# A change to a kernel

A Trainium2 kernel in raw Bass. Each change is traced through the code before it is run; then its result is given, and at the end why.

## The inputs

From the reference program:

~~~python
D_MODEL = 2048
BATCH = 1
SEQ = 256
DEPTH = 1
N_MIXERS = 4
Q_BLOCK = 128
EPS = 1e-6
FOX_HEADS = 16
FOX_HEAD_DIM = D_MODEL // FOX_HEADS
LRU_WIDTH = 2688
LRU_BLOCKS = 16
LRU_BLOCK_DIM = LRU_WIDTH // LRU_BLOCKS
CONV_WIDTH = 4
LRU_C = 8.0
SB_HEADS = 16
SB_HEAD_DIM = D_MODEL // SB_HEADS
MLSTM_HEADS = 4
MLSTM_QK_DIM = D_MODEL // 2 // MLSTM_HEADS
MLSTM_V_DIM = D_MODEL // MLSTM_HEADS
MLSTM_CHUNK = 64
MLSTM_M_INIT = -1e30
D_FF = 4 * D_MODEL
N_ATT_HEADS = 8
HEAD_DIM = 128
ATT_WIDTH = N_ATT_HEADS * HEAD_DIM
MOBA_BLOCK = 256
MOBA_TOPK = 3
Q_CHUNK = 128
N_SGU_GROUPS = 8
SGU_GROUP_DIM = 128
SGU_WIDTH = N_SGU_GROUPS * SGU_GROUP_DIM
SGU_CHUNK = 128
IN_SPLITS = (ATT_WIDTH, ATT_WIDTH, ATT_WIDTH, ATT_WIDTH,
             SGU_WIDTH, SGU_WIDTH, SGU_WIDTH,
             D_MODEL, D_MODEL)
IN_WIDTH = 4 * ATT_WIDTH + 3 * SGU_WIDTH + 2 * D_MODEL
NEG_INF = -1e30
_drawn_inputs = setup_inputs
def setup_inputs(seed=0):
    out = dict(first_inputs(seed))
    for name, value in second_inputs(seed + 1).items():
        if name != "x":
            out[name + "_2"] = value
    return out
def setup_inputs(seed=0):
    import zlib
    import numpy as np
    out = dict(_drawn_inputs(seed))
    spreads = {}
    factors = {'norm_g_2': 8.0,
     'q_norm_g_2': 25.024,
     'k_norm_g_2': 26.042,
     'sgu_norm_g_2': 27.012,
     'b_spatial_2': 4.703}
    for name, (base, spread) in spreads.items():
        noise = np.random.default_rng([zlib.crc32(name.encode()), seed]).standard_normal(out[name].shape)
        drawn = base * np.exp(spread * noise) if base else spread * noise
        out[name] = __import__('jax').numpy.asarray(drawn.astype(out[name].dtype))
    for name, factor in factors.items():
        out[name] = (out[name] * factor).astype(out[name].dtype)
    return out
~~~

## The kernel

This version passes the check below. Parts that the changes do not touch are left out, as marked.

~~~python
from contextlib import ExitStack
import concourse.bass as bass
from concourse import mybir
ALU = mybir.AluOpType
ACT = mybir.ActivationFunctionType
AX = mybir.AxisListType
F32 = mybir.dt.float32
F32R = mybir.dt.float32r
P = 128
TOK = 256
NT = TOK // P
D = 2048
KT = D // P
FOX_HEADS = 16
MOBA_HEADS = 8
FF_GROUPS = 4
CHUNK = 1024
RING = 4
TILE_CHUNKS = 2
GROUP_CHUNKS = 8
GROUP_COLS = 512
EPS = 1e-6
SCALE = float(P) ** -0.5
NEG = -1e30
GELU_CUBE = 0.044715
GELU_SCALE = 0.7978845608028654
CLOCK_STEPS = (10, 12, 24)
CLOCK_STEPS_FIRST = 14
PHASES = [("fox_v", 32), ("fox_qk", 64), ("fox_out", 32), ("mlp", 256), ("qkv", 64), ("sgu_uz", 48),
          ("gates", 64), ("proj_b", 16), ("proj_a", 16), ("out", 32)]
FIRST = {}
for _name, _n in PHASES:
    FIRST[_name] = sum(n for m, n in PHASES[:len(FIRST)])
N_CHUNKS = sum(n for _, n in PHASES)
TILES_BEFORE = {"fox_qk": 0, "mlp": 32, "sgu_uz": 96, "gates": 120, "proj_b": 152, "proj_a": 168}
GROUPS_BEFORE = {"fox_v": 0, "fox_out": 4, "mlp": 8, "qkv": 24, "out": 32}
def one(ap, index):
    if isinstance(index, int):
        return ap[:, index, :]
    return ap[:, bass.ds(index, 1), :].rearrange("p a n -> p (a n)")
def build(nc, stream, x, fox_w_f, fox_b_f, norm_rows, norm_cols, w_spatial, b_spatial, head_cols, out):
    fox_scratch = nc.dram_tensor("cum_rows", (FOX_HEADS, TOK), F32, kind="Internal").ap()
    with ExitStack() as ctx:
        def sb(name, shape, dt=F32):
            return ctx.enter_context(nc.sbuf_tensor(name, shape, dt))
        def sem(name):
            return ctx.enter_context(nc.semaphore(name))
# ... lines 48 to 50 left out
        res = sb("res", [P, NT, D])
# ... lines 52 to 123 left out
        bank = [ctx.enter_context(nc.psum_tensor(f"bank{n}", [P, 512], F32)) for n in range(8)]
# ... lines 125 to 130 left out
        def turn_bank(norm, j):
            return bank[(6, 7, 4, 5)[j % 4] if norm == 1 else 6 + j % 2]
# ... lines 133 to 169 left out
        res_added = sem("res_added")
# ... lines 171 to 253 left out
        def _(sp):
            def load(c, slot):
                sp.dma_start(raw[:, slot, :],
                             stream[bass.ds(c, 1), :, :].rearrange("a p n -> p (a n)")
                             if not isinstance(c, int) else stream[c, :, :]).then_inc(raw_landed[slot], 16)
            x_rows = x[0].rearrange("(t p) n -> p t n", p=P)
            for slot in range(RING):
# ... lines 261 to 274 left out
        def _(pe):
            def tile_chunk_halves(c, slot, dst, k0, x_both, first, last, before={}):
                pe.wait_ge(lo_ready, c + 1)
                for k in range(8):
                    if k in before:
                        before[k]()
                    w = slice(k * P, (k + 1) * P)
                    pe.matmul(dst[:, :], w_hi[:, slot, w], x_both[:, k0 + k, :], start=first and k == 0,
                              stop=False)
                    mm = pe.matmul(dst[:, 0:TOK], w_lo[:, slot, w], x_both[:, k0 + k, 0:TOK], start=False,
                                   stop=last and k == 7)
                mm.then_inc(chunk_done, 1)
            def tile_chunk(c, slot, dst, k0, x_hi, x_lo, first, last):
                pe.wait_ge(lo_ready, c + 1)
                for k in range(8):
                    w = slice(k * P, (k + 1) * P)
                    parts = ((w_hi, x_hi), (w_hi, x_lo), (w_lo, x_hi))
                    for n, (wt, xt) in enumerate(parts):
                        mm = pe.matmul(dst[:, 0:TOK], wt[:, slot, w], xt[:, k0 + k, :],
                                       start=first and k == 0 and n == 0, stop=last and k == 7 and n == 2)
                mm.then_inc(chunk_done, 1)
            def feature_tile(c, slot, taken, b, halves=True):
                pe.wait_ge(tile_taken[b], taken + 1)
                for half in range(TILE_CHUNKS):
                    if halves:
                        tile_chunk_halves(c + half, slot + half, tile_sum[b], 8 * half, h_both, half == 0,
                                          half == 1)
                    else:
                        tile_chunk(c + half, slot + half, tile_sum[b], 8 * half, h_hi, h_lo, half == 0, half == 1)
            def group_chunk(c, slot, j, dst, x_hi, x_lo):
# ... lines 305 to 309 left out
                for k, t in steps:
                    w = slice(k * GROUP_COLS, (k + 1) * GROUP_COLS)
                    tt = slice(t * P, (t + 1) * P)
                    parts = ((x_hi, w_hi), (x_lo, w_hi), (x_hi, w_lo))
                    for n, (xt, wt) in enumerate(parts):
                        mm = pe.matmul(dst[t][:, :], xt[:, 2 * j + k, tt], wt[:, slot, w],
                                       start=j == 0 and k == 0 and n == 0, stop=last and k == 1 and n == 2)
                    if last and k == 1 and t == 0:
                        mm.then_inc(half_group_done, 1)
                mm.then_inc(chunk_done, 1)
            def group_pair(c, taken, x_hi, x_lo, before={}, after={}):
                for g in range(2):
                    pe.wait_ge(group_taken[g], taken + 1)
                    for j in range(GROUP_CHUNKS):
                        if g == 0 and j in before:
                            before[j]()
                        group_chunk(c + (g * GROUP_CHUNKS + j), j % RING, j, group_bank[g], x_hi, x_lo)
                        if g == 0 and j in after:
                            after[j]()
            def keep_clock(n):
                for _ in range(n):
                    pe.transpose(tile_sum[1][:, 0:P], ident[:, :], ident[:, :])
            def turn_norm(norm, j):
                n = 8 * norm + j
                if norm == 0:
                    pe.wait_ge(x_in[j // 2], 16)
                else:
                    pe.wait_ge(res_added, 16 * (norm - 1) + 2 * j + 2)
                if norm != 1 and n >= 2:
                    pe.wait_ge(h_ready, n - 1)
                if norm == 1 and j == 2:
                    pe.wait_ge(group_taken[1], 5)
                if norm == 1 and j >= 4:
                    pe.wait_ge(h_ready, n - 3)
                for k in range(2):
                    for t in range(NT):
                        to = k * TOK + t * P
                        f0 = j * 256 + k * P
                        mm = pe.transpose(turn_bank(norm, j)[:, to:to + P], res[:, t, f0:f0 + P], ident[:, :])
                mm.then_inc(xt_done, 1)
            def norm_before(norm):
                ahead = 2 if norm == 1 else 1
                def first():
                    keep_clock(CLOCK_STEPS[norm])
                    for j in range(ahead + 1):
                        turn_norm(norm, j)
                    if norm == 0:
                        keep_clock(CLOCK_STEPS_FIRST)
                    pe.wait_ge(h_ready, 8 * norm + 1)
                def later(j):
                    def run():
                        if j + ahead < 8:
                            turn_norm(norm, j + ahead)
                        pe.wait_ge(h_ready, 8 * norm + j + 1)
                    return run
                return {0: first, **{j: later(j) for j in range(1, 8)}}
            def scores(n):
                pe.wait_ge(q_ready, n + 1)
                pe.wait_ge(k_ready, n + 1)
                pe.matmul(score[:, 0:P], q_head[:, 0:P], k_head[:, 0:P], start=True, stop=True)
                pe.matmul(score[:, P:384], q_head[:, P:TOK], k_head[:, :], start=True,
                          stop=True).then_inc(s_done, 1)
            def turn_probs(n):
                pe.wait_ge(prob_ready, 2 * n + 2)
                for b in range(3):
                    mm = pe.transpose(turned[:, b * P:(b + 1) * P], prob[:, b * P:(b + 1) * P], ident[:, :])
                mm.then_inc(t_done, 1)
            def weigh_values(n):
                pe.wait_ge(probT_ready, n + 1)
                pe.wait_ge(v_head_ready, n + 1)
                if not isinstance(n, int) or n >= 1:
                    pe.wait_ge(att_ready, n)
                pe.matmul(pv_sum[:, 0:TOK], v_head[:, 0, :], probT[:, 0:TOK], start=True, stop=False)
                pe.matmul(pv_sum[:, P:TOK], v_head[:, 1, :], probT[:, TOK:384], start=False,
                          stop=True).then_inc(pv_done, 1)
# ... lines 385 to 392 left out
            def rows_of_rstd(norm):
                pe.wait_ge(diag_ready, norm)
                for t in range(NT):
                    mm = pe.matmul(score[:, t * P:(t + 1) * P], ones[:, :], rstd_diag[:, t, :],
                                   start=True, stop=True)
                mm.then_inc(rows_done, 1)
            def turn_gates():
                pe.wait_ge(f_rows_ready, 1)
                for t in range(NT):
                    mm = pe.transpose(turned[:, 256 + 16 * t:272 + 16 * t], f_rows[:, t * P:(t + 1) * P],
                                      ident[0:FOX_HEADS, 0:FOX_HEADS])
                mm.then_inc(f_turned, 1)
# ... lines 405 to 414 left out
            def fox_head(h, heads_before):
                c = FIRST["fox_qk"] + h * 4
                feature_tile(c, 0, h, 0)
                if heads_before >= 2:
                    turn_probs(h - 2)
                if heads_before >= 1:
                    scores(h - 1)
                feature_tile(c + 2, 2, h, 1)
                if heads_before >= 2:
                    weigh_values(h - 2)
# ... lines 425 to 428 left out
            def heads_in(j):
                return lambda: pe.wait_ge(att_ready, 2 * j + 2)
            def tail(*steps):
                def run():
                    for step, n in steps:
                        step(n)
                return run
# ... lines 436 to 439 left out
            def mlp_group(g, start):
                c = FIRST["mlp"] + g * 64
                with pe.Fori(start, 8) as i:
                    for b in range(2):
                        feature_tile(c + (i * 4 + 2 * b), 2 * b, g * 8 + (i + 16), b)
                def hidden_in(j):
                    return lambda: pe.wait_ge(ff_ready, g * 16 + (2 * j + 2))
                with pe.Fori(0, 2) as i:
                    group_pair(c + (i * 16 + 32), g * 2 + (i + 4), a_hi, a_lo,
                               before={j: hidden_in(j) for j in range(8)})
# ... lines 450 to 496 left out
                def lap(i, after={}):
                    for s in range(4):
                        pe.wait_ge(tile_taken[s % 2], i * 2 + (TILES_BEFORE[name] // 2 + s // 2 + 1))
                        tile_chunk(FIRST[name] + (i * 4 + s), s, tile_sum[s % 2], k0, a_hi, a_lo, True, True)
                        if s in after:
                            after[s]()
# ... lines 503 to 513 left out
            def merged_in(j):
                return lambda: pe.wait_ge(merged_ready, 2 * j + 2)
# ... lines 516 to 518 left out
        def _(act):
            def split(c, slot, lap):
                act.wait_ge(chunk_done, c + 1)
                act.wait_ge(raw_landed[slot], lap * 16 + 16)
                nc.scalar.activation(w_hi[:, slot, :], raw[:, slot, :], ACT.Copy).then_inc(hi_ready, 1)
            def splits(c, lap, slots):
                for s in slots:
                    split(c + s, s, lap)
            def norm_block(norm, j):
                n = 8 * norm + j
                act.wait_ge(xt_done, n + 1)
                for k in range(2):
                    kt = 2 * j + k
                    nc.scalar.activation(h_hi[:, kt, :], turn_bank(norm, j)[:, k * TOK:(k + 1) * TOK], ACT.Copy,
                                         scale=cols[:, norm, kt:kt + 1]).then_inc(xt_hi, 1)
            def exps(n):
                act.wait_ge(max_ready, n * 2 + 2)
                nc.scalar.activation(prob[:, 0:P], logit[:, 0:P], ACT.Exp, bias=neg_max[:, 0:1],
                                     accum_out=row_sum[:, 0:1]).then_inc(exp_ready, 1)
                nc.scalar.activation(prob[:, P:384], logit[:, P:384], ACT.Exp, bias=neg_max[:, 1:2],
                                     accum_out=row_sum[:, 1:2]).then_inc(exp_ready, 1)
            def keep_probT(n):
                act.wait_ge(t_done, n + 1)
                nc.scalar.activation(probT[:, :], turned[:, 0:384], ACT.Copy).then_inc(probT_ready, 1)
            def fox_att_hi(n):
                act.wait_ge(pv_done, n + 1)
                nc.scalar.activation(one(a_hi, n), pv_sum[:, 0:TOK], ACT.Copy).then_inc(att_hi, 1)
# ... lines 546 to 552 left out
            def res_square(norm, n):
                b, t = n // 2, n % 2
                if norm > 0:
                    act.wait_ge(res_added, 16 * (norm - 1) + 4 * b + 4)
                if n > 0:
                    act.wait_ge(sumsq_ready, 8 * norm + n)
                nc.scalar.activation(junk, res[:, t, b * GROUP_COLS:(b + 1) * GROUP_COLS], ACT.Square,
                                     accum_out=sq_sum[:, t, b:b + 1]).then_inc(sumsq_ready, 1)
            def first_split(s):
                act.wait_ge(raw_landed[s], 16)
                nc.scalar.activation(w_hi[:, s, :], raw[:, s, :], ACT.Copy).then_inc(hi_ready, 1)
# ... lines 564 to 610 left out
            def group_squares(c, g, n, sums, done):
                act.wait_ge(half_group_done, 4 + n + 1)
                for t in range(NT):
                    if t == 1:
                        act.wait_ge(chunk_done, c + GROUP_CHUNKS)
                    if t == 1:
                        act.wait_ge(done, 2 * n + 1)
                    elif n >= 1:
                        act.wait_ge(done, 2 * n)
                    nc.scalar.activation(junk, group_bank[g][t][:, :], ACT.Square,
                                         accum_out=sums[:, t, n:n + 1]).then_inc(done, 1)
# ... lines 622 to 641 left out
            def mlp_tiles(g, i):
                c = FIRST["mlp"] + g * 64
                lap = g * 16 + (FIRST["mlp"] // RING + 1)
                for b in range(2):
                    tile = g * 16 + (i * 2 + b)
                    c_b = c + (i * 4 + 2 * b)
                    split(c_b, 2 * b, lap + i)
                    act.wait_ge(relu2_ready, tile + 1)
                    nc.scalar.activation(one(a_hi, i * 2 + b), relu2[b], ACT.Copy).then_inc(ff_hi, 1)
                    split(c_b + 1, 2 * b + 1, lap + i)
            def mlp_group(g, start, last):
                c = FIRST["mlp"] + g * 64
# ... lines 654 to 660 left out
                for n in range(4):
                    for j in range(7):
                        k = 32 + 8 * n + j
                        split(c + k, j % RING, (c + k) // RING + 1)
                    for t in range(NT):
                        act.wait_ge(ff_sum_ready, 24 + 2 * n + t + 1)
                        if 2 * n + t > 0:
                            act.wait_ge(ff_sq, 2 * n + t)
                        nc.scalar.activation(junk, group_sum[:, t, n * GROUP_COLS:(n + 1) * GROUP_COLS],
                                             ACT.Square, accum_out=sq_sum[:, t, n:n + 1]).then_inc(ff_sq, 1)
                    k = 32 + 8 * n + 7
                    split(c + k, 3, (c + k) // RING + 1)
            mlp_tiles(0, 0)
            mlp_group(0, 1, False)
            with act.Fori(1, FF_GROUPS - 1) as g:
                mlp_group(g, 0, False)
            mlp_group(FF_GROUPS - 1, 0, True)
            c = FIRST["qkv"]
            norm_block(2, 0)
            norm_block(2, 1)
            for n in range(2):
                for j in range(8):
                    k = 8 * n + j
                    if n == 0 and j + 2 < 8:
                        norm_block(2, j + 2)
                    split(c + k, j % RING, (c + k) // RING + 1)
                    if n == 0 and 2 <= j < 6:
                        res_square(2, 2 * (j - 2))
                        res_square(2, 2 * (j - 2) + 1)
                act.wait_ge(rstd_ready, 3)
                for t in range(NT):
                    m = 2 * n + t
                    cols_n = slice(n * GROUP_COLS, (n + 1) * GROUP_COLS)
                    nc.scalar.activation(vb[:, t, cols_n], group_bank[n][t][:, :], ACT.Copy,
                                         scale=rstd[:, t:t + 1]).then_inc(vb_x, 1)
                    if m >= 2:
                        act.wait_ge(vb_sums, m - 1)
                    nc.scalar.activation(gelu_a[:, t, :], group_bank[n][t][:, :], ACT.Square,
                                         scale=rstd[:, t:t + 1]).then_inc(vb_sq1, 1)
                act.wait_ge(vb_sq1, 2 * n + 2)
                act.sem_inc(group_taken[n], 1)
                for t in range(NT):
                    m = 2 * n + t
                    act.wait_ge(vb_cube, m + 1)
                    nc.scalar.activation(gelu_a[:, t, :], gelu_b[:, t, :], ACT.Tanh,
                                         scale=GELU_SCALE).then_inc(vb_tanh, 1)
                for t in range(NT):
                    m = 2 * n + t
                    act.wait_ge(vb_gelu, m + 1)
                    nc.scalar.activation(gelu_a[:, t, :], vb[:, t, n * GROUP_COLS:(n + 1) * GROUP_COLS],
                                         ACT.Square).then_inc(vb_sq2, 1)
            with act.Fori(1, 4) as i:
                for g in range(2):
                    c_g = FIRST["qkv"] + (i * 16 + 8 * g)
                    lap = i * 4 + (FIRST["qkv"] // RING + 1 + 2 * g)
                    splits(c_g, lap, range(RING))
                    splits(c_g + 4, lap + 1, range(RING))
                    for t in range(NT):
                        m = i * 4 + (2 * g + t - 4)
                        act.wait_ge(qkv_sums, m + 1)
                        nc.scalar.activation(gelu_a[:, t, :], group_bank[g][t][:, :], ACT.Square,
                                             scale=rstd[:, t:t + 1]).then_inc(qkv_sq, 1)
            def uz_chunks(base, i, b):
                return (FIRST["sgu_uz"] + base * 16 + (i * 4 + 2 * b),
                        i + (FIRST["sgu_uz"] // RING + base * 4 + 1))
            act.wait_ge(qkv_sums, 14)
            with act.Fori(0, 4) as i:
                for b in range(2):
                    g = i * 2 + b
                    c, lap = uz_chunks(0, i, b)
                    split(c, 2 * b, lap)
                    act.wait_ge(uz_scaled, g + 1)
                    nc.scalar.activation(uz_a[b], uz_x[b], ACT.Square).then_inc(uz_sq, 1)
                    split(c + 1, 2 * b + 1, lap)
                    act.wait_ge(uz_cube, g + 1)
                    nc.scalar.activation(uz_b[b], uz_a[b], ACT.Tanh, scale=GELU_SCALE).then_inc(uz_tanh, 1)
            with act.Fori(0, 4) as i:
                for b in range(2):
                    g = i * 2 + b
                    c, lap = uz_chunks(1, i, b)
                    split(c, 2 * b, lap)
                    act.wait_ge(uz_scaled, g + 9)
                    nc.scalar.activation(uz_a[b], uz_x[b], ACT.Tanh, scale=0.5).then_inc(zb_tanh, 1)
# ... lines 744 to 754 left out
            def moba_att_hi(n):
                act.wait_ge(att_f_ready, n - 15)
                nc.scalar.activation(one(a_hi, n - FOX_HEADS), att_f[:, :], ACT.Copy).then_inc(att_hi, 1)
            def gate_head(h, first):
                n = h + FOX_HEADS
                def gate_tile(u, within=None):
                    c = FIRST["gates"] + h * 8 + 2 * u
                    s = (2 * u) % RING
                    lap = h * 2 + (FIRST["gates"] // RING + 1 + u // 2)
                    split(c, s, lap)
                    if within is not None:
                        within(n)
                    split(c + 1, s + 1, lap)
                    act.wait_ge(gate_scaled, h * 4 + (u + 1))
                    nc.scalar.activation(one(gate, h * 4 + u), one(gate, h * 4 + u), ACT.Tanh,
                                         scale=0.5).then_inc(gate_ready, 1)
# ... lines 771 to 799 left out
        def _(dve):
            def rest(c, slot):
                dve.wait_ge(hi_ready, c + (RING + 1))
                nc.vector.tensor_tensor(w_lo[:, slot, :], raw[:, slot, :], w_hi[:, slot, :].bitcast(F32),
                                        ALU.subtract).then_inc(lo_ready, 1)
            def rests(c, slots):
                for s in slots:
                    rest(c + s, s)
            def norm_block(norm, j):
                n = 8 * norm + j
                dve.wait_ge(xt_hi, 2 * n + 2)
                for k in range(2):
                    kt = 2 * j + k
                    ins = nc.vector.scalar_tensor_tensor(
                        out=h_lo[:, kt, :], in0=turn_bank(norm, j)[:, k * TOK:(k + 1) * TOK],
                        scalar=cols[:, norm, kt:kt + 1], in1=h_hi[:, kt, :].bitcast(F32),
                        op0=ALU.mult, op1=ALU.subtract)
                ins.then_inc(h_ready, 1)
            def soften(n, add):
                dve.wait_ge(s_done, n + 1)
                nc.vector.tensor_tensor(logit[:, :], score[:, 0:384], add[:, :], ALU.add).then_inc(logit_ready, 1)
                dve.wait_ge(logit_ready, n + 1)
                nc.vector.tensor_reduce(neg_max[:, 0:1], logit[:, 0:P], AX.X, ALU.max,
                                        negate=True).then_inc(max_ready, 1)
                nc.vector.tensor_reduce(neg_max[:, 1:2], logit[:, P:384], AX.X, ALU.max,
                                        negate=True).then_inc(max_ready, 1)
            def normalise(n):
                dve.wait_ge(exp_ready, n * 2 + 2)
                nc.vector.reciprocal(row_inv[:, :], row_sum[:, :]).then_inc(inv_ready, 1)
                dve.wait_ge(inv_ready, n + 1)
                nc.vector.tensor_scalar(prob[:, 0:P], prob[:, 0:P], row_inv[:, 0:1], None,
                                        ALU.mult).then_inc(prob_ready, 1)
                nc.vector.tensor_scalar(prob[:, P:384], prob[:, P:384], row_inv[:, 1:2], None,
                                        ALU.mult).then_inc(prob_ready, 1)
            def fox_att_lo(n):
                dve.wait_ge(att_hi, n + 1)
                nc.vector.tensor_tensor(one(a_lo, n), pv_sum[:, 0:TOK], one(a_hi, n).bitcast(F32),
                                        ALU.subtract).then_inc(att_ready, 1)
            def add_halves(dst, bank_rows):
                return nc.vector.tensor_reduce(dst, bank_rows[:, :].rearrange("p (s t) -> p t s", s=2), AX.X,
                                               ALU.add)
            for s in (*tile_taken, *group_taken):
                dve.sem_inc(s, 1)
            def first_rest(s):
                dve.wait_ge(hi_ready, s + 1)
                nc.vector.tensor_tensor(w_lo[:, s, :], raw[:, s, :], w_hi[:, s, :].bitcast(F32),
                                        ALU.subtract).then_inc(lo_ready, 1)
            def scale_of_rows(norm):
                dve.wait_ge(sumsq_ready, 8 * norm + 8)
                nc.vector.tensor_reduce(sq_all[:, :], sq_sum[:, :, :], AX.X, ALU.add).then_inc(mean_ready, 1)
            def diagonal(norm):
                dve.wait_ge(rstd_ready, norm)
                for t in range(NT):
                    ins = nc.vector.tensor_scalar(rstd_diag[:, t, :], ident[:, :], rstd[:, t:t + 1], None, ALU.mult)
                ins.then_inc(diag_ready, 1 if norm == 1 else 2)
            def keep_rows(n):
                dve.wait_ge(rows_done, n)
                nc.vector.tensor_copy(rstd_rows[:, :], score[:, 0:TOK]).then_inc(rows_ready, 1)
            def keep_v(n):
                g = n % 2
                dve.wait_ge(chunk_done, FIRST["fox_v"] + 8 * (n + 1))
                cols_n = slice(n * GROUP_COLS, (n + 1) * GROUP_COLS)
                for t in range(NT):
                    nc.vector.tensor_scalar(fox_v[:, t, cols_n], group_bank[g][t][:, :], rstd[:, t:t + 1], None,
                                            ALU.mult).then_inc(v_ready, 1)
                dve.wait_ge(v_ready, 2 * n + 2)
                dve.sem_inc(group_taken[g], 1)
# ... lines 867 to 896 left out
            for t in range(NT):
                nc.vector.scalar_tensor_tensor(out=f_z[:, t, :], in0=turned[:, 256 + 16 * t:272 + 16 * t],
                                               scalar=rstd[:, t:t + 1], in1=b_f[:, t, :], op0=ALU.mult,
                                               op1=ALU.add).then_inc(f_z_ready, 1)
            dve.wait_ge(f_z_ready, 2)
            nc.vector.scalar_tensor_tensor(out=f_abs, in0=f_z, scalar=-1.0, in1=f_z, op0=ALU.mult,
# ... lines 903 to 917 left out
            def fox_head(h, heads_before):
# ... lines 919 to 938 left out
                if heads_before >= 1:
                    normalise(h - 1)
                rest(c + 3, 3)
                if heads_before >= 2:
                    fox_att_lo(h - 2)
# ... lines 944 to 948 left out
            def total_squares():
                nc.vector.tensor_reduce(sq_all[:, :], sq_sum[:, :, :], AX.X, ALU.add).then_inc(post_mean, 1)
            c = FIRST["fox_out"]
            for n in range(4):
                for j in range(8):
                    if j == 7:
                        cols_n = slice(n * GROUP_COLS, (n + 1) * GROUP_COLS)
                        dve.wait_ge(rowg_in, 16)
                        for t in range(NT):
                            dve.wait_ge(group_sq, 2 * n + t + 1)
                            if n == 3 and t == 1:
                                total_squares()
                            nc.vector.tensor_tensor(group_sum[:, t, cols_n], group_bank[n % 2][t][:, :],
                                                    rowg[:, cols_n], ALU.mult).then_inc(group_gained, 1)
                        dve.wait_ge(group_gained, 2 * n + 2)
                        dve.sem_inc(group_taken[n % 2], 1)
                    if 8 * n + j < 31:
                        rest(c + 8 * n + j, j % RING)
                    if n == 0 and j == 1:
                        dve.wait_ge(bias_ready, 16)
                        soften(15, bias)
                    if n == 0 and j == 2:
                        normalise(15)
                    if n == 0 and j == 3:
                        fox_att_lo(14)
                    if n == 0 and j == 5:
                        fox_att_lo(15)
            def add_block(norm, j):
                cols_j = slice(j * 256, (j + 1) * 256)
                for t in range(NT):
                    nc.vector.scalar_tensor_tensor(out=res[:, t, cols_j], in0=group_sum[:, t, cols_j],
                                                   scalar=post_rstd[:, t:t + 1], in1=res[:, t, cols_j],
                                                   op0=ALU.mult, op1=ALU.add).then_inc(res_added, 1)
            dve.wait_ge(post_ready, 1)
            for j in range(3):
                add_block(1, j)
            for j in range(8):
                norm_block(1, j)
                if j == 1:
                    rest(c + 31, 3)
                if j + 3 < 8:
                    add_block(1, j + 3)
            def mlp_tiles(g, i):
                c = FIRST["mlp"] + g * 64
                for b in range(2):
                    tile = g * 16 + (i * 2 + b)
                    kt = i * 2 + b
                    c_b = c + (i * 4 + 2 * b)
                    rest(c_b, 2 * b)
                    dve.wait_ge(chunk_done, c_b + 2)
                    add_halves(hidden[b], tile_sum[b]).then_inc(hidden_summed, 1)
                    dve.wait_ge(hidden_summed, tile + 1)
                    dve.sem_inc(tile_taken[b], 1)
                    nc.vector.scalar_tensor_tensor(out=relu2[b], in0=hidden[b], scalar=0.0, in1=hidden[b],
                                                   op0=ALU.max, op1=ALU.mult).then_inc(relu2_ready, 1)
                    dve.wait_ge(ff_hi, tile + 1)
                    nc.vector.tensor_tensor(one(a_lo, kt), relu2[b], one(a_hi, kt).bitcast(F32),
                                            ALU.subtract).then_inc(ff_ready, 1)
                    rest(c_b + 1, 2 * b + 1)
            def mlp_group(g, start, last):
                c = FIRST["mlp"] + g * 64
                with dve.Fori(start, 8) as i:
                    mlp_tiles(g, i)
                if start == 1:
                    scale_of_rows(1)
                    dve.wait_ge(rstd_ready, 2)
                    nc.vector.tensor_tensor(rstd_sq[:, :], rstd[:, :], rstd[:, :],
# ... lines 1016 to 1018 left out
                def add_group(n, b):
                    for t in range(NT):
                        if t == 0:
                            dve.wait_ge(half_group_done, g * 4 + (n + 9))
                        else:
                            dve.wait_ge(chunk_done, c + (n * 8 + 40))
                        dst = group_sum[:, t, bass.ds(n * GROUP_COLS, GROUP_COLS)]
                        nc.vector.scalar_tensor_tensor(out=dst, in0=group_bank[b][t][:, :],
                                                       scalar=rstd_sq[:, t:t + 1], in1=dst, op0=ALU.mult,
                                                       op1=ALU.add).then_inc(ff_sum_ready, 1)
                    dve.wait_ge(ff_sum_ready, g * 8 + (n * 2 + 2))
                    dve.sem_inc(group_taken[b], 1)
# ... lines 1031 to 1037 left out
                for n in range(4):
                    cols_n = slice(n * GROUP_COLS, (n + 1) * GROUP_COLS)
                    rests(c + 32 + 8 * n, range(RING))
                    rests(c + 36 + 8 * n, range(RING - 1))
                    add_group(n, n % 2)
                    if n < 3:
                        rest(c + 39 + 8 * n, 3)
                    dve.wait_ge(rowg_in, 32)
                    for t in range(NT):
                        dve.wait_ge(ff_sq, 2 * n + t + 1)
                        if n == 3 and t == 1:
                            total_squares()
                        nc.vector.tensor_tensor(group_sum[:, t, cols_n], group_sum[:, t, cols_n],
                                                rowg[:, cols_n], ALU.mult).then_inc(group_gained, 1)
            mlp_tiles(0, 0)
            mlp_group(0, 1, False)
            with dve.Fori(1, FF_GROUPS - 1) as g:
                mlp_group(g, 0, False)
            mlp_group(FF_GROUPS - 1, 0, True)
            dve.wait_ge(group_gained, 16)
            dve.wait_ge(post_ready, 2)
            add_block(2, 0)
            add_block(2, 1)
            norm_block(2, 0)
            rest(FIRST["qkv"] - 1, 3)
            add_block(2, 2)
            norm_block(2, 1)
            add_block(2, 3)
            c = FIRST["qkv"]
            for n in range(2):
                for j in range(8):
                    if n == 0 and j + 2 < 8:
                        norm_block(2, j + 2)
                        if j < 4:
                            add_block(2, j + 4)
                    rest(c + 8 * n + j, j % RING)
                if n == 0:
                    scale_of_rows(2)
                    diagonal(3)
                cols_n = slice(n * GROUP_COLS, (n + 1) * GROUP_COLS)
                for t in range(NT):
                    m = 2 * n + t
                    dve.wait_ge(vb_sq1, m + 1)
                    nc.vector.tensor_scalar(gelu_b[:, t, :], gelu_a[:, t, :], GELU_CUBE, 1.0, ALU.mult,
                                            ALU.add).then_inc(vb_step, 1)
                    dve.wait_ge(vb_step, m + 1)
                    nc.vector.tensor_tensor(gelu_b[:, t, :], gelu_b[:, t, :], vb[:, t, cols_n],
                                            ALU.mult).then_inc(vb_cube, 1)
                for t in range(NT):
                    m = 2 * n + t
                    dve.wait_ge(vb_tanh, m + 1)
                    nc.vector.scalar_tensor_tensor(out=vb[:, t, cols_n], in0=gelu_a[:, t, :], scalar=1.0,
                                                   in1=vb[:, t, cols_n], op0=ALU.add,
                                                   op1=ALU.mult).then_inc(vb_gelu, 1)
                for t in range(NT):
                    m = 2 * n + t
                    dve.wait_ge(vb_sq2, m + 1)
                    nc.vector.tensor_reduce(vb_sq[:, t, 4 * n:4 * n + 4],
                                            gelu_a[:, t, :].rearrange("p (h d) -> p h d", h=4), AX.X,
                                            ALU.add).then_inc(vb_sums, 1)
            keep_rows(2)
            dve.wait_ge(vb_sums, 4)
            dve.sem_inc(qkv_sums, 2)
            with dve.Fori(1, 4) as i:
                for g in range(2):
                    c_g = FIRST["qkv"] + (i * 16 + 8 * g)
                    rests(c_g, range(RING))
                    rests(c_g + 4, range(RING))
                    for t in range(NT):
                        m = i * 4 + (2 * g + t - 4)
                        dve.wait_ge(qkv_sq, m + 1)
                        nc.vector.tensor_scalar(qkv[:, t, bass.ds(i * 1024 + (g * 512 - 1024), GROUP_COLS)],
                                                group_bank[g][t][:, :], rstd[:, t:t + 1], None,
                                                ALU.mult).then_inc(qkv_in, 1)
                        nc.vector.tensor_reduce(head_sq[:, t, bass.ds(i * 8 + (4 * g - 8), 4)],
                                                gelu_a[:, t, :].rearrange("p (h d) -> p h d", h=4), AX.X,
                                                ALU.add).then_inc(qkv_sums, 1)
                    dve.wait_ge(qkv_in, i * 4 + (2 * g + 2 - 4))
                    dve.sem_inc(group_taken[g], 1)
# ... lines 1117 to 1130 left out
            with dve.Fori(0, 4) as i:
                for b in range(2):
# ... lines 1133 to 1136 left out
                    dve.wait_ge(uz_sq, g + 1)
                    nc.vector.tensor_scalar(uz_b[b], uz_a[b], GELU_CUBE, 1.0, ALU.mult, ALU.add).then_inc(uz_step, 1)
                    dve.wait_ge(uz_step, g + 1)
                    nc.vector.tensor_tensor(uz_a[b], uz_b[b], uz_x[b], ALU.mult).then_inc(uz_cube, 1)
                    rest(c + 1, 2 * b + 1)
                    dve.wait_ge(uz_tanh, g + 1)
                    nc.vector.scalar_tensor_tensor(out=one(u_gelu, g), in0=uz_b[b], scalar=1.0,
                                                   in1=uz_x[b], op0=ALU.add, op1=ALU.mult).then_inc(u_ready, 1)
            dve.wait_ge(scale_made, 2)
            dve.wait_ge(sgu_in, 32)
            with dve.Fori(0, 4) as i:
                for b in range(2):
# ... lines 1149 to 1151 left out
                    for t in range(NT):
                        nc.vector.scalar_tensor_tensor(out=mixed[:, t * P:(t + 1) * P],
                                                       in0=mix_bank[b][:, t * P:(t + 1) * P], scalar=hscale[:, 2:3],
                                                       in1=one(b_s, g), op0=ALU.mult,
                                                       op1=ALU.add).then_inc(mixed_ready, 1)
                    rest(c, 2 * b)
                    scale_tile(b, c, g + 8)
# ... lines 1159 to 1162 left out
                    nc.vector.scalar_tensor_tensor(out=uz_b[b], in0=uz_a[b], scalar=1.0, in1=uz_x[b],
                                                   op0=ALU.add, op1=ALU.mult).then_inc(zb_silu, 1)
                    dve.wait_ge(zb_silu, g + 1)
                    dve.wait_ge(mixed_u, g + 1)
# ... lines 1167 to 1171 left out
            with dve.Fori(0, 4) as i:
                for b in range(2):
# ... lines 1174 to 1178 left out
                    nc.vector.scalar_tensor_tensor(out=one(za_silu, g), in0=uz_a[b], scalar=1.0,
                                                   in1=uz_x[b], op0=ALU.add, op1=ALU.mult).then_inc(za_ready, 1)
                    rest(c + 1, 2 * b + 1)
            def moba_gated(n):
                dve.wait_ge(pv_done, n + 1)
                nc.vector.scalar_tensor_tensor(out=att_f[:, :], in0=pv_sum[:, 0:TOK], scalar=0.5,
                                               in1=one(za_silu, n - FOX_HEADS), op0=ALU.mult,
                                               op1=ALU.mult).then_inc(att_f_ready, 1)
            def moba_att_lo(n):
                dve.wait_ge(att_hi, n + 1)
                dve.wait_ge(att_f_ready, n - 15)
                nc.vector.tensor_tensor(one(a_lo, n - FOX_HEADS), att_f[:, :],
                                        one(a_hi, n - FOX_HEADS).bitcast(F32),
                                        ALU.subtract).then_inc(att_ready, 1)
# ... lines 1193 to 1224 left out
            def merge_tile(f, s):
                c = FIRST["proj_b"] + f
                dve.wait_ge(chunk_done, c + 1)
                nc.vector.scalar_tensor_tensor(out=one(merge_b, f), in0=one(gate, f + 16), scalar=1.0,
                                               in1=tile_sum[s % 2][:, 0:TOK], op0=ALU.add,
                                               op1=ALU.mult).then_inc(mb_ready, 1)
                dve.wait_ge(mb_ready, f + 1)
                dve.sem_inc(tile_taken[s % 2], 1)
                rest(c, s)
# ... lines 1234 to 1242 left out
            with dve.Fori(0, 4) as i:
                for s in range(4):
# ... lines 1245 to 1252 left out
                    nc.vector.tensor_tensor(merge_s[s % 2], merge_t[s % 2], one(merge_b, f),
                                            ALU.add).then_inc(merged_f, 1)
                    rest(c, s)
                    dve.wait_ge(merged_hi, f + 1)
# ... lines 1257 to 1260 left out
            for n in range(4):
# ... lines 1262 to 1265 left out
                for t in range(NT):
# ... lines 1267 to 1270 left out
                    nc.vector.tensor_tensor(group_sum[:, t, cols_n], group_bank[n % 2][t][:, :],
                                            res[:, t, cols_n], ALU.add).then_inc(out_ready, 1)
                dve.wait_ge(out_ready, 2 * n + 2)
                dve.sem_inc(group_taken[n % 2], 1)
        @block.gpsimd
        def _(pool):
# ... lines 1277 to 1284 left out
            def pow_norm(dst, n, var, ready):
                nc.gpsimd.tensor_scalar(mean_sq[:, :], sq_all[:, :], 1.0 / D, EPS, ALU.mult,
                                        ALU.add).then_inc(var, 1)
                pool.wait_ge(var, n)
                nc.gpsimd.tensor_tensor(dst[:, :], mean_sq[:, :], half_neg[:, 0:2], ALU.pow).then_inc(ready, 1)
# ... lines 1290 to 1316 left out
            def stage_fox(h, first):
# ... lines 1318 to 1321 left out
                nc.gpsimd.tensor_tensor(bias[:, 0:P], rows[:, 0:P], c0.broadcast_to([P, P]),
                                        ALU.add).then_inc(bias_step, 1)
                nc.gpsimd.tensor_tensor(bias[:, P:384], rows, c1.broadcast_to([P, TOK]),
                                        ALU.add).then_inc(bias_step, 1)
                pool.wait_ge(bias_step, h * 2 + 2)
                nc.gpsimd.tensor_tensor(bias[:, :], bias[:, :], mask[:, :], ALU.add).then_inc(bias_ready, 1)
                if not first:
                    pool.wait_ge(pv_done, h)
# ... lines 1330 to 1334 left out
            pow_norm(post_rstd, 1, post_var, post_ready)
            pool.wait_ge(res_added, 16)
            nc.gpsimd.memset(wide[:, 0:NT * D], 0.0).then_inc(zeroed, 1)
            pool.wait_ge(mean_ready, 2)
# ... lines 1339 to 1350 left out
            nc.gpsimd.tensor_scalar(vb_sq[:, :, :], vb_sq[:, :, :], 0.25 / P, EPS, ALU.mult,
                                    ALU.add).then_inc(hvar, 1)
            pool.wait_ge(hvar, 1)
            nc.gpsimd.tensor_tensor(vb_rstd[:, :, :].rearrange("p t h -> p (t h)"),
# ... lines 1355 to 1357 left out
            def rows_by_head(dst, src, r, h):
                for t in range(NT):
                    s = src[:, t, bass.ds(h * P, P)]
                    c = r[:, t, bass.ds(h, 1)].broadcast_to([P, P])
                    ins = nc.gpsimd.tensor_tensor(dst[:, t, :], s, c, ALU.mult)
                return ins
# ... lines 1364 to 1371 left out
            nc.gpsimd.tensor_scalar(head_sq[:, :, :], head_sq[:, :, :], 1.0 / P, EPS, ALU.mult,
                                    ALU.add).then_inc(hvar, 1)
            pool.wait_ge(hvar, 2)
            nc.gpsimd.tensor_tensor(head_rstd[:, :, :].rearrange("p t h -> p (t h)"),
# ... lines 1376 to 1378 left out
            def stage_moba(h, first):
                if not first:
                    pool.wait_ge(qk_turned, h)
                rows_by_head(qk_norm[:, 0:2, :], qkv, head_rstd, h).then_inc(qk_norm_ready, 1)
                rows_by_head(qk_norm[:, 2:4, :], qkv, head_rstd, h + 8).then_inc(qk_norm_ready, 1)
                if first:
                    pool.wait_ge(mixed_ready, 16)
                else:
                    pool.wait_ge(pv_done, h + FOX_HEADS)
                nc.gpsimd.tensor_copy(v_head[:, :, :],
                                      qkv[:, :, bass.ds(h * P + 2048, P)]).then_inc(v_head_ready, 1)
# ... lines 1390 to 1392 left out
def feature_tiles(w):
    k, f = w.shape
    return w.reshape(k // 1024, 8, P, f // P, P).transpose(3, 0, 2, 1, 4).reshape(-1, P, CHUNK)
def token_groups(w):
    k, f = w.shape
    return w.reshape(k // 256, 2, P, f // GROUP_COLS, GROUP_COLS).transpose(3, 0, 2, 1, 4).reshape(-1, P, CHUNK)
def kernel(**inputs):
# ... lines 1400 to 1433 left out
    aps = [nc.dram_tensor(f"in_{name}", v.shape, mybir.dt.from_np(v.dtype), kind="ExternalInput").ap()
           for name, v in arrays.items()]
    out = nc.dram_tensor("out", (1, TOK, D), F32, kind="ExternalOutput").ap()
# ... lines 1437 to 1440 left out
~~~

## The check

Each version is built for the chip and then run in the instruction-level simulator with its race detector on. The run must end, and the outputs must be finite and agree with the reference within bounds. A version can fail by a data race, a semaphore race, a deadlock, NaN or inf, wrong values, a read of memory that it has not written, or a refusal by the build. The simulator fills memory that was never written with NaN and refuses most reads of bytes that still belong to an earlier tile.

## Change 1, to the kernel above

~~~diff
--- before.py
+++ after.py
@@ -334,7 +334,8 @@
                 if norm == 0:
                     pe.wait_ge(x_in[j // 2], 16)
                 else:
-                    pe.wait_ge(res_added, 16 * (norm - 1) + 2 * j + 2)
+                    pe.wait_ge(res_added, 4 * (j // 2) + 4 if norm == 1 and j >= 4
+                               else 16 * (norm - 1) + 2 * j + 2)
                 if norm != 1 and n >= 2:
                     pe.wait_ge(h_ready, n - 1)
                 if norm == 1 and j == 2:
@@ -679,11 +680,12 @@
             norm_block(2, 0)
             norm_block(2, 1)
             for n in range(2):
-                for j in range(8):
-                    k = 8 * n + j
+                def split_next(j):
+                    split(c + 8 * n + j, j % RING, (c + 8 * n + j) // RING + 1)
+                for j in range(2 * n, 8):
                     if n == 0 and j + 2 < 8:
                         norm_block(2, j + 2)
-                    split(c + k, j % RING, (c + k) // RING + 1)
+                    split_next(j)
                     if n == 0 and 2 <= j < 6:
                         res_square(2, 2 * (j - 2))
                         res_square(2, 2 * (j - 2) + 1)
@@ -699,11 +701,15 @@
                                          scale=rstd[:, t:t + 1]).then_inc(vb_sq1, 1)
                 act.wait_ge(vb_sq1, 2 * n + 2)
                 act.sem_inc(group_taken[n], 1)
+                if n == 0:
+                    split_next(8)
                 for t in range(NT):
                     m = 2 * n + t
                     act.wait_ge(vb_cube, m + 1)
                     nc.scalar.activation(gelu_a[:, t, :], gelu_b[:, t, :], ACT.Tanh,
                                          scale=GELU_SCALE).then_inc(vb_tanh, 1)
+                if n == 0:
+                    split_next(9)
                 for t in range(NT):
                     m = 2 * n + t
                     act.wait_ge(vb_gelu, m + 1)
@@ -973,12 +979,12 @@
                         fox_att_lo(14)
                     if n == 0 and j == 5:
                         fox_att_lo(15)
-            def add_block(norm, j):
-                cols_j = slice(j * 256, (j + 1) * 256)
+            def add_block(norm, j, blocks=1):
+                cols_j = slice(j * 256, (j + blocks) * 256)
                 for t in range(NT):
                     nc.vector.scalar_tensor_tensor(out=res[:, t, cols_j], in0=group_sum[:, t, cols_j],
                                                    scalar=post_rstd[:, t:t + 1], in1=res[:, t, cols_j],
-                                                   op0=ALU.mult, op1=ALU.add).then_inc(res_added, 1)
+                                                   op0=ALU.mult, op1=ALU.add).then_inc(res_added, blocks)
             dve.wait_ge(post_ready, 1)
             for j in range(3):
                 add_block(1, j)
@@ -986,8 +992,10 @@
                 norm_block(1, j)
                 if j == 1:
                     rest(c + 31, 3)
-                if j + 3 < 8:
-                    add_block(1, j + 3)
+                if j == 0:
+                    add_block(1, 3)
+                if j in (1, 3):
+                    add_block(1, j + 3, 2)
             def mlp_tiles(g, i):
                 c = FIRST["mlp"] + g * 64
                 for b in range(2):
@@ -1065,14 +1073,15 @@
             add_block(2, 3)
             c = FIRST["qkv"]
             for n in range(2):
-                for j in range(8):
+                for j in range(2 * n, 8):
                     if n == 0 and j + 2 < 8:
                         norm_block(2, j + 2)
                         if j < 4:
                             add_block(2, j + 4)
+                    if n == 0 and j == 7:
+                        scale_of_rows(2)
                     rest(c + 8 * n + j, j % RING)
                 if n == 0:
-                    scale_of_rows(2)
                     diagonal(3)
                 cols_n = slice(n * GROUP_COLS, (n + 1) * GROUP_COLS)
                 for t in range(NT):
@@ -1083,12 +1092,16 @@
                     dve.wait_ge(vb_step, m + 1)
                     nc.vector.tensor_tensor(gelu_b[:, t, :], gelu_b[:, t, :], vb[:, t, cols_n],
                                             ALU.mult).then_inc(vb_cube, 1)
+                if n == 0:
+                    rest(c + 8, 0)
                 for t in range(NT):
                     m = 2 * n + t
                     dve.wait_ge(vb_tanh, m + 1)
                     nc.vector.scalar_tensor_tensor(out=vb[:, t, cols_n], in0=gelu_a[:, t, :], scalar=1.0,
                                                    in1=vb[:, t, cols_n], op0=ALU.add,
                                                    op1=ALU.mult).then_inc(vb_gelu, 1)
+                if n == 0:
+                    rest(c + 9, 1)
                 for t in range(NT):
                     m = 2 * n + t
                     dve.wait_ge(vb_sq2, m + 1)
~~~

### Trace

1. Hunks in order.
 - PE `turn_norm`: the `res_added` threshold for norm 1, j >= 4 becomes `4 * (j // 2) + 4`.
 - ACT qkv: `split_next` helper; the n = 1 loop starts at j = 2.
 - ACT: `split_next(8)` after `act.sem_inc(group_taken[n], 1)`, `split_next(9)` after the tanh pair, both for n = 0. Touched: `w_hi`, `raw` slots 0 and 1, `hi_ready`.
 - DVE `add_block`: a `blocks` width; `res_added` rises by `blocks` per instruction.
 - DVE norm 1 loop: single block 3, then pairs 4-5 and 6-7.
 - DVE qkv: n = 1 starts at j = 2; `scale_of_rows(2)` moves before `rest(c + 7, 3)`.
 - DVE: `rest(c + 8, 0)` after the cubes, `rest(c + 9, 1)` after the gelus. Touched: `w_lo`, `lo_ready`.

2. Count of `res_added` in norm 1. Blocks 0, 1, 2 add two each: 2, 4, 6. After `norm_block(1, 0)`, block 3 gives 8. After `norm_block(1, 1)` and `rest(c + 31, 3)`, `add_block(1, 4, 2)` covers columns 1024:1536; t = 0 gives 10, t = 1 gives 12. After `norm_block(1, 3)`, `add_block(1, 6, 2)` covers 1536:2048 and gives 14, then 16. Both slices are 512 columns within D = 2048, with equal shapes in `res` and `group_sum`. An increment of 2 on a DVE instruction has a precedent in `diagonal`.

3. Can a turn read `res` before both token tiles are added? At 10 only t = 0 of blocks 4 and 5 is done, so the old threshold 10 for j = 4 would have been too low. The new ones are j = 4: 12, j = 5: 12, j = 6: 16, j = 7: 16. The low ones are 2, 4, 6, 8 for j = 0..3, each exact. Norm 2 keeps `16 * (norm - 1) + 2 * j + 2`, that is 18 to 32, and its `add_block(2, j)` calls keep blocks = 1. Closed by the new expression.

4. Other readers of the count. `res_square(1, n)` waits `4 * b + 4`: 4, 8, 12, 16, for columns `b * 512`. At 12 blocks 4 and 5 are complete for both t; at 16 all are. The Pool `memset(wide...)` waits 16, the end of the last add. All increments come from DVE, whose queue the Trainium skill's PSUM page describes as strict FIFO, so no second source can meet these waits. Placement of the norm 1 squares on ACT is in left-out lines; the helper that they would call is printed.

5. Could the higher thresholds lock PE against DVE? With ahead = 2, PE runs turns 0, 1, 2 first, and turn 4 in `later(2)`, after `later(1)` waited `h_ready` 10, which is `norm_block(1, 1)`. The pair 4-5 follows that block after only `rest(c + 31, 3)`, in the same place where block 4 stood. Turn 5 in `later(3)` needs 12 too. Turn 6 in `later(4)` follows `h_ready` 12, that is `norm_block(1, 3)`, directly before pair 6-7. Turn 7 comes later. DVE needs xt 0..3 to reach the second pair, and turns 0..3 need at most 8. Every add stands at its old place or earlier, so no cycle.

6. Are the earlier adds of blocks 5 and 7 safe? They read `group_sum`, complete after `dve.wait_ge(group_gained, 2 * n + 2)` with n = 3, and `post_rstd`, behind `dve.wait_ge(post_ready, 1)`. The turn of a new block reads only after its threshold, and turn banks keep their `h_ready` waits. Nothing in PSUM moves here.

7. Split bookkeeping, c = 384. `split(c)` waits for chunk c and prepares chunk c + 4. For n = 0 ACT does k = 0..7, then 8 (slot 0, lap 392 // 4 + 1 = 99, wait `raw_landed[0]` 1600), then 9 (slot 1, lap 99). For n = 1 `range(2, 8)` gives k = 10..15 with slots 2, 3, 0, 1, 2, 3. The sequence is 0..15 once each. `split_next` reads n during its own iteration and c stays 384. DVE does rests 0..7, then 8, 9, then 10..15, in the same order, so `hi_ready` and `lo_ready` counts keep their meaning. The Fori from i = 1 starts at c + 16 as before.

8. Does `split_next(8)` wait for something behind it? It waits `chunk_done` 393, PE's first chunk of group 1. That chunk's `w_lo` comes from `rest(c + 4)`, already done at j = 4 on DVE. PE also needs `group_taken[1]`, last incremented in `add_group` of the mlp, for n = 3, before the qkv adds. The body of `group_chunk` is partly left out. If PE places `rows_of_rstd` nearby, its `diag_ready` comes from `diagonal(3)`, which DVE runs before any of the new rests.

9. ACT against DVE, n = 0. ACT: vb and square for both t, `group_taken[0]`, split 8, tanh 0 and 1 (wait `vb_cube` 1, 2), split 9, then squares (wait `vb_gelu` 1, 2). DVE: cubes 1, 2 (wait `vb_sq1` 1, 2), rest 8 (wait `hi_ready` 397, from split 8), gelus (wait `vb_tanh`), rest 9 (wait 398, from split 9), reduces (wait `vb_sq2`). Split 8 does not need the cubes; tanh needs cubes placed before rest 8; split 9 needs chunk 393, whose low part is rest 5; the gelus precede rest 9. Each wait points backwards, hence no loop.

10. n = 1 trips. Splits 10 and 11 wait chunks 394 and 395, prepared by rests 6 and 7. Split 12 waits chunk 396, prepared by rest 8; split 13 needs rest 9; split 15 needs rest 11 and waits `chunk_done` 400, so `group_bank[1]` is final when ACT reads it. For n = 0, split 7 still waits `chunk_done` 392, and ACT reads `group_bank[0]` after it.

11. Overwrites by the new split and rest. Split 8 writes `w_hi` slot 0 after chunk 392 is done there. Rest 8 writes `w_lo` slot 0 behind `hi_ready` 397, which follows that same PE completion. `raw` slot 0 is reloaded by SP in left-out lines; the `lo_ready` order that they could use is unchanged. `gelu_a`, `gelu_b` and `vb` are not touched by either, so their neighbours on the two queues keep their waits.

12. `scale_of_rows(2)` earlier: it waits `sumsq_ready` 24. The eight squares sit on ACT at j = 2..5, needing `res_added` up to 32 from `add_block(2, 7)` at DVE j = 3. DVE reaches j = 7 after rest 6, whose split 6 follows the squares on ACT, so the wait is already satisfiable. Pool may then rewrite `rstd` one rest sooner, but `rest(c + 7, 3)` reads only `raw` and `w_hi`. `sq_all` was last read by Pool before `post_ready` 2, awaited before `add_block(2, 0)`. The read in `diagonal(3)` keeps `rstd_ready` 3.

13. Weighing: the riskiest new access is the PE read of `res` blocks 4 to 7, where one increment covers half of two blocks; thresholds 12 and 16 close it. The interleaved rests form no cycle and keep the chunk order. Left-out lines could hold another `res_added` waiter, but the printed ones all land on full pairs. The forecast is a pass.

Verdict before the run: it passes the check (chance of passing: 92 in 100).

### Result

The version passed the check.

## Why change 1 passed

A near version failed with a data race:

~~~text
RaceCondition: Single-core race (core 0)
READ(res) without proper synchronization with prior op WRITE(res) which is DVE instruction #368, but this READ is only synchronized with DVE instructions through #367.
Prior Instruction I-6452 : DVE TensorScalarPtr out=[dt.float32@res_set+3072:[[4096, 128], [1, 512]]] in=[dt.float32@wide_set+3072:[[6144, 128], [1, 512]], dt.float32@post_rstd_set+1:[[2, 128], [1, 1]], dt.float32@res_set+3072:[[4096, 128], [1, 512]]] op0=AluOpType.mult reverse0=False op1=AluOpType.add reverse1=False apply_transpose=False is_tensor_scalar_addr=False is_scalar_tensor_tensor=True is_tensor_tensor_scan=False negate_second_output=False  update:S[res_added]+=2
[cut]
~~~

From that version to this one:

~~~diff
--- before.py
+++ after.py
@@ -335,5 +335,6 @@
                     pe.wait_ge(x_in[j // 2], 16)
                 else:
-                    pe.wait_ge(res_added, 16 * (norm - 1) + 2 * j + 2)
+                    pe.wait_ge(res_added, 4 * (j // 2) + 4 if norm == 1 and j >= 4
+                               else 16 * (norm - 1) + 2 * j + 2)
                 if norm != 1 and n >= 2:
                     pe.wait_ge(h_ready, n - 1)
~~~

The place most easily broken is the widened residual add. `add_block(1, 4, 2)` issues two DVE instructions, t = 0 and t = 1, each covering columns 1024:1536 and adding 2 to `res_added`. The count goes 8, 10, 12; for `add_block(1, 6, 2)` it goes 12, 14, 16. PE's `turn_norm(1, j)` transposes `res[:, t, f0:f0 + P]` for both t, so it may start only at 12 or 16. The line `4 * (j // 2) + 4 if norm == 1 and j >= 4` gives 12, 12, 16, 16 for j = 4..7.

The near version kept `16 * (norm - 1) + 2 * j + 2`, which is 10 for j = 4. The message names the unprotected write: `res_set+3072` with 512 columns. 3072 is 2048 + 1024, hence t = 1 of blocks 4 and 5, with scalar `post_rstd_set+1` and `update:S[res_added]+=2`. The READ was ordered only through #367, likely the t = 0 add, while #368 was needed. The reader's name is cut; it is likely the turn of j = 4. The old 14 for j = 6 would have the same gap (not run); 12 and 16 for j = 5 and 7 were already enough.

The kernel before the change was protected because each single block raised the count by 1 per t, so 10 meant both tiles of block 4. The deciding rule, that a wait on the semaphore that the writes raise must, where nothing else orders the read, cover every increment of the writes read, comes from code and message.

On a chip. No chip run of this version is shown, and a pass in the simulator leaves that open.

The trace in hindsight. The forecast was right. Step 3 decided it: it found that at 10 only t = 0 of blocks 4 and 5 is done and that the old threshold "would have been too low", which is the near version's race. Recounted: 12, 12, 16, 16; lap 99 and the `raw_landed` wait 1600; `hi_ready` 397 and 398; `sumsq_ready` 24. Left-out lines carried part of step 4 (norm 1 squares), step 8 (`group_chunk`, placement of `rows_of_rstd`) and step 11 (reloads of `raw`). The pass settles these for the simulator, along with the wait orders of steps 5, 9, 10 and 12.

To carry over. When one instruction is widened to do several blocks and its semaphore increment grows, recount the value after each instruction and check that every waiter's threshold lies past the last one whose bytes it reads, here t = 1 as well as t = 0.
